# A change to a kernel

A Trainium2 kernel in raw Bass. Each change is traced through the code before it is run; then its result is given, and at the end why.

## The inputs

From the reference program:

~~~python
D_MODEL = 1024
BATCH = 1
SEQ = 256
DEPTH = 2
GRID_W = 64
CTX_LEN = 256
HEAD_DIM = 64
ATTN_HEADS = 8
KV_HEADS = 2
Q_PER_KV = ATTN_HEADS // KV_HEADS
ATTN_WIDTH = ATTN_HEADS * HEAD_DIM
KV_WIDTH = KV_HEADS * HEAD_DIM
WINDOW = 128
BLOCK = 128
FOURIER_GROUPS = 4
FOURIER_GROUP_DIM = 64
FOURIER_WIDTH = FOURIER_GROUPS * FOURIER_GROUP_DIM
CONV_GROUPS = 4
CONV_WIDTH = 256
CONV_TAPS = 3
MIX_WIDTH = ATTN_WIDTH + FOURIER_WIDTH + CONV_WIDTH
PROJ_SIZES = (ATTN_WIDTH, KV_WIDTH, KV_WIDTH, ATTN_WIDTH,
              FOURIER_WIDTH, FOURIER_WIDTH,
              CONV_WIDTH, CONV_WIDTH, CONV_WIDTH, CONV_WIDTH)
PROJ_WIDTH = 2 * ATTN_WIDTH + 2 * KV_WIDTH + 2 * FOURIER_WIDTH + 4 * CONV_WIDTH
ROPE_FREQS = HEAD_DIM // 4
ROPE_BASE = 10000.0
NORM_EPS = 1e-6
N_EVEN = (DEPTH + 1) // 2
N_ODD = DEPTH // 2
N_MOD = 9
D_FF = 2816
EPS = 1e-6
DA_HEADS = 4
DA_HD = 64
DA_VD = 2 * DA_HD
ML_HEADS = 4
ML_QK = 64
ML_V = 128
ML_CONV = 3
GLA_HEADS = 4
GLA_K = 128
CHUNK = 64
def setup_inputs(seed=0):
    out = dict(first_inputs(seed))
    for name, value in second_inputs(seed + 1).items():
        if name != "x":
            out[name + "_2"] = value
    return out
def setup_inputs(seed=0):
    import zlib
    import numpy as np
    out = dict(_drawn_inputs(seed))
    spreads = {}
    factors = {'b_mod': 3.092,
     'sink': 21.561,
     'conv_b': 8.0,
     'mlstm_conv_b_2': 3.831,
     'mlstm_norm_g_2': 3.322}
    for name, (base, spread) in spreads.items():
        noise = np.random.default_rng([zlib.crc32(name.encode()), seed]).standard_normal(out[name].shape)
        drawn = base * np.exp(spread * noise) if base else spread * noise
        out[name] = jnp.asarray(drawn.astype(out[name].dtype))
    for name, factor in factors.items():
        out[name] = (out[name] * factor).astype(out[name].dtype)
    return out
~~~

## The kernel

This version passes the check below. Parts that the changes do not touch are left out, as marked.

~~~python
import math
from contextlib import ExitStack
import numpy as np
import concourse.bass as bass
from concourse import mybir
F32 = mybir.dt.float32
U32 = mybir.dt.uint32
F32R = mybir.dt.float32r
ALU = mybir.AluOpType
ACT = mybir.ActivationFunctionType
AX = mybir.AxisListType
P = 128
D = 1024
KC = D // P
SEQ = 256
CTX = 256
NT = SEQ + CTX
# ... lines 18 to 35 left out
STAGE = 2
RING = 4
# ... lines 38 to 40 left out
SEG = 256
FIRST = 2 * D // SEG
# ... lines 43 to 88 left out
CONST_COLS = {}
_at = 0
for _n, _a in CONST.items():
    CONST_COLS[_n] = (_at, _a.shape[1])
    _at += _a.shape[1]
CONST_W = _at
KEPT_W = CONST_COLS["mmask"][0]
class Phase:
    def __init__(self, kind, rises, **kw):
        self.kind, self.rises, self.kw, self.start = kind, rises, kw, {}
    def at(self, name, k=0):
        return self.start.get(name, 0) + k
# ... lines 101 to 115 left out
def plan():
    ph = []
    def add(kind, rises, **kw):
        ph.append(Phase(kind, rises, **kw))
# ... lines 120 to 126 left out
    def gemm(w, col0, n, evac, tok=(0, NT), src="h", ks=(KC,), row0=0, fed=True, peel=False, sumsq=None, hper=0, order=tuple(range(KC)), rises=None, **kw):
        per = 2 if evac == "tok" else len(ks)
        r = gemm_rises(n, per, evac, fed, sumsq, (tok[1] - tok[0]) // SEQ)
        for name, count in (rises or {}).items():
            r[name] = r.get(name, 0) + count
        host = None
        if hper:
            host, hosted = take(hper * (n // 4))
# ... lines 135 to 142 stand in the diff
            r.update({"t_ready": KC, "hi_ready": KC, "h_ready": KC})
        else:
            r["normed"] = KC * (nt // SEQ)
        add("norm", r, mode=mode, nt=nt, n=n, **kw)
    out_rises = {"hi_ready": KC, "h_ready": KC, "w_hi": LEAD, "w_ready": LEAD}
    queue = [dict(block=b, l=l, seg0=0, segs=(3, 9)[b] * D // SEG) for b in range(2) for l in range(DEPTH)]
# ... lines 149 to 167 stand in the diff
            gemm(("w_in", l), 1792, 8, "copy", dst=14, fed=False, hper=4)
            modvec(0, 0, (1,))
            modvec(0, 1, (0,))
        else:
            gemm(("w_in", l), 0, 4, "copy", tok=(0, nt), dst=0, extra="post_c",
                 rises={"rstd_ready": 1, "added": 4, "presq": 3, "pre_added": 2})
# ... lines 174 to 189 left out
        if both:
            gemm(("w_out", l), 0, 4, "post", tok=(0, nt), dst=0, l=l, sumsq="y", hper=4, order=OUT_ORDER, clear=True, adds=4,
                 rises={"sq_used": 4, "sums_clear": 1})
            host, hosted = take(4)
            add("cross", {**hosted, "unit_done": 4, "w_hi": 4, "w_ready": 4, "x_done": 4, **{f"bank_free{b}": 2 for b in range(4)}, "sq_ready": 8, "sq_used": 6,
                          "ms_sum": 3, "rms_ready": 3, "diag_ready": 3, "rstd_ready": 2, "added": 4, "presq": 4, "pre_added": 2, **HALF_H}, l=l, host=host)
        else:
            gemm(("w_out", l), 0, 4, "post", tok=(0, nt), dst=0, l=l, sumsq="y", hper=2, order=OUT_ORDER, clear=True, adds=4, extra="sum_ctx2", norm=(2, 0), first=-3, done=(0, 0, 0),
                 rises={"sq_used": 4, "sums_clear": 1, "ms_sum": 1, "rms_ready": 1, "diag_ready": 1, "rstd_ready": 1, "presq": 4, "pre_added": 2, "t_ready": 2})
            gemm(("w_out", l), 512, 4, "post", tok=(0, nt), dst=4, l=l, sumsq="y", order=OUT_ORDER, clear=False, adds=3, extra="pre_ctx2", norm=(2, 0),
                 first=1, done=(2, 0, 0), rises={"sq_used": 3, "t_ready": 6, "hi_ready": 8, "h_ready": 8})
            add("mask", {})
    for l in range(DEPTH):
        last = l == DEPTH - 1
# ... lines 204 to 267 left out
def build_program(nc, t, const, out):
    phases, total = plan()
    seen = {}
    with ExitStack() as stack:
# ... lines 272 to 282 left out
        def over(name, base, at, shape, dt=F32):
            return nc.alloc_sbuf_tensor_at(name, shape, dt, offset=base_of[base] + 4 * at)
        resid = over("resid", "resid", 0, [P, KC, NT])
# ... lines 286 to 293 left out
        scr = over("scr", "scr", 0, [P, 2 * RING * KC * P])
        modw = over("modw", "modw", 0, [P, 2, KC, SEG])
        deep = over("deep", "modw", 0, [P, DEEP, KC, P])
        first_w = [modw[:, n] for n in range(2)] + [over(f"first_w{n}", "big", (n - 2) * KC * SEG, [P, KC, SEG]) for n in range(2, FIRST)]
# ... lines 298 to 308 left out
        cst = sb("cst", [P, KEPT_W + CONST_COLS["mmask"][1]])
        rows1 = sb("rows1", [120, P])
# ... lines 311 to 316 left out
        ps = stack.enter_context(nc.psum_tensor("ps", [P, 8, BANK], F32))
        epsc = sb("epsc", [P, 1])
        work = vtok[:, :, :].rearrange("p a d -> p (a d)")
        sq = work[:, 0:1024].rearrange("p (s n) -> p s n", n=NT)
        sqsum, diag = work[:, 1024:1536], work[:, 1536:2048]
# ... lines 322 to 326 left out
        def rstd_of(v):
            return ps[:, 6 + v, 0:SEQ]
        ones = sb("ones", [P, SEQ])
        wfbd = over("wfbd", "wfbd", 0, [P, 4, P])
# ... lines 331 to 333 left out
        small = sb("small", [P, 256])
# ... lines 335 to 339 left out
        def S(name):
            if name not in sems:
                sems[name] = stack.enter_context(nc.semaphore(name))
            return sems[name]
        def up(ins, name, times=1, by=1):
            seen[name] = seen.get(name, 0) + times * by
            return ins.then_inc(S(name), by)
        def C(name):
            a, n = CONST_COLS[name]
            a = KEPT_W if name == "wmask" else a
            return cst[:, a:a + n]
# ... lines 351 to 356 left out
        first_full = [S(f"first_full{s}") for s in range(FIRST)]
        ident = C("ident")
        ropeC, ropeS = C("rope")[:, 0:SEQ], C("rope")[:, SEQ:2 * SEQ]
        dftn = C("dftn").rearrange("p (t c n) -> p t c n", t=2, c=2)
        wmask = [C("wmask")[:, 3 * P:7 * P], C("wmask")[:, 0:4 * P]]
# ... lines 362 to 364 left out
        onesPP = ones[:, 0:P]
        xstage = vtok[:, :, :]
# ... lines 367 to 370 left out
        def weight(key):
            w = t[key[0]]
            for i in key[1:]:
                w = w[i]
            return w
        def evacuated(eng, p):
            for b in range(8):
                if p.at(f"bank_free{b}"):
                    eng.wait_ge(S(f"bank_free{b}"), p.at(f"bank_free{b}"))
# ... lines 380 to 382 left out
        def turns(eng, n, step, peel=False):
            full = n // step
            if peel and n % step == 0:
                full -= 1
            if full > 1:
                with eng.Fori(0, full) as i:
                    yield i, range(step), full
            elif full == 1:
# ... lines 391 to 404 stand in the diff
            v = u - first_deep
            return deep[:, v % DEEP], deep_full[v % DEEP], i * (16 * turn // DEEP) + (16 * (v // DEEP) + 16), DEEP
        def splits(p, i, j, rounds):
            k = p.kw
            for s in range(k["per"]):
                x = j * k["per"] + s + LEAD
                if rounds > 1 or k["fed"] or i * k["step"] * k["per"] + x < k["n"] * k["per"]:
                    yield x
        def vectors(eng, rows, parts):
            k = 0
            for name, n in parts:
# ... lines 416 to 441 stand in the diff
            eng.dma_start(sinkb[:, :], t["sink"].partition_broadcast(P)).then_inc(S("consts_in"), 16)
# ... lines 443 to 448 stand in the diff
                for d in range(2):
                    at = 3072 + 8 * g + 4 * d
                    eng.dma_start(wgate[:, :, 64 * g + 32 * d:64 * g + 32 * d + 4], evw[:, :, at:at + 4],
# ... lines 452 to 458 left out
        ROWS1 = (("c", 8), ("c_ctx", 8), ("c_2", 8), ("c_ctx_2", 8), ("g_pre", 16), ("g_post", 16), ("norm_g_2", 48), ("final_g_2", 8))
# ... lines 460 to 465 left out
        def sp_segment(eng, p, i, per_turn, x):
            m = p.kw["host"] or p.kw
            blk, l = m["block"], m["l"]
            w = (t["w_mod"], t["ada_w_2"])[blk][l].rearrange("(k p) n -> p k n", p=P)
            b = (t["b_mod"], t["ada_b_2"])[blk]
            par = x % 2
            cols = bass.ds((i * per_turn + (m["seg0"] + x)) * SEG, SEG)
            before = p.at(f"mod_sum{par}") + x // 2
            if before or not isinstance(i, int):
                eng.wait_ge(S(f"mod_sum{par}"), i * (per_turn // 2) + before)
            eng.dma_start(modw[:, par], w[:, :, cols]).then_inc(mod_full[par], 16)
            eng.dma_start(modb[0:2, par, :], b[l:l + 1, cols].broadcast_to([2, SEG])).then_inc(mod_full[par], 16)
        def sp_mask(eng, p):
            eng.wait_ge(S("negmax_ready"), p.at("negmax_ready"))
            a, n = CONST_COLS["mmask"]
            eng.dma_start(C("mmask"), const[:, a:a + n]).then_inc(S("smalls_in"), 16)
        def sp_four(eng, p, w, cols, segments=False):
            w3 = w.rearrange("(k p) n -> p k n", p=P)
            for n, col in enumerate(cols):
                u = p.at("unit_done", n)
                slot, full, _, again = arrival(u)
                eng.wait_ge(S("w_ready"), u - again + 1)
                eng.dma_start(slot[:, :, :], w3[:, 0:KC, col:col + P]).then_inc(full, 16)
# ... lines 489 to 491 left out
        def sp_cross(eng, p):
            sp_four(eng, p, weight(("w_out", p.kw["l"])), [(4 + n) * P for n in range(4)], True)
            for a in range(2):
                eng.dma_start(big3[:, 8 + 4 * a:12 + 4 * a, SEQ:NT], t["ctx_2"][a * P:(a + 1) * P, :]
                              .rearrange("p (c n) -> p c n", n=SEQ)).then_inc(S("tokens_in"), 16)
        def sp_head(eng, p):
# ... lines 498 to 503 stand in the diff
                eng.wait_ge(S("mod_rows"), total["mod_rows"])
            for i, js, _ in turns(eng, k["n"], step):
                for j in js:
# ... lines 507 to 514 stand in the diff
                        elif k["evac"] == "tok":
                            col = i * (4 * P) + (k["col0"] + (2 * j + s) * P)
                        else:
# ... lines 518 to 525 stand in the diff
        def sp_store(eng, p):
            for tile in range(2):
                for half in range(2):
                    eng.wait_ge(S("out_sb"), 2 * tile + half + 1)
# ... lines 530 to 532 left out
        mm, tr = nc.tensor.matmul, nc.tensor.transpose
        def pe_setup(eng, p):
            eng.wait_ge(S("rows_in"), 16 * (len(ROWS1) + 1))
            up(tr(ps[:, 0, 0:120], rows1[:, :], ident[0:120, 0:120]), "rows_T")
        def pe_load(eng, p):
            eng.wait_ge(S("tokens_in"), 32)
            eng.wait_ge(S("rows_sb"), 1)
# ... lines 540 to 543 left out
        def pe_rows(eng, p, i, per_turn, x, rounds):
            m = p.kw["host"] or p.kw
            par = x % 2
            eng.wait_ge(mod_full[par], i * (16 * per_turn) + (16 * (p.at("mod_rows") - FIRST) + 32 * (x // 2) + 32))
# ... lines 548 to 561 left out
        def pe_first(eng, p):
# ... lines 563 to 566 left out
            def rows(n):
                eng.wait_ge(first_full[n], 16)
                if n >= 2:
                    eng.wait_ge(S(f"mod_sum{n % 2}"), n // 2)
                for k in range(KC):
                    j = k % 4
                    last = mm(ps[32 * j:32 * j + 32, n % 2, 0:SEG], svec[:, 0, k, :], first_w[n][:, k, :], start=k < 4, stop=k >= 4)
                up(last, "mod_rows")
            def cols(n):
                eng.wait_ge(S(f"mod_sum{n % 2}"), n // 2 + 1)
                if n >= 2:
                    eng.wait_ge(S("mod_kept"), n - 1)
# ... lines 579 to 599 stand in the diff
            nt = p.kw["nt"]
            for name in ("mod_sum1", "mod_kept"):
                if p.at(name):
                    eng.wait_ge(S(name), p.at(name))
            halves = [slice(v * SEQ, (v + 1) * SEQ) for v in range(nt // SEQ)]
            eng.wait_ge(S("sq_used"), p.at("sq_used"))
            for v, cols in enumerate(halves):
                pe_half_sums(v, [sqsum[:, cols]], True, False)
            for v, cols in enumerate(halves):
                eng.wait_ge(S("sq_half"), p.at("sq_half", v + 1 - len(halves)))
# ... lines 610 to 614 left out
        def pe_half_sums(v, parts, first, final):
            for a in range(2):
                for n, part in enumerate(parts):
                    last = mm(half_sums(v)[:, a * 64:(a + 1) * 64], part[:, a * P:(a + 1) * P], ones[:, 0:64],
                              start=first and a + n == 0, stop=final and n == len(parts) - 1, skip_group_check=True)
            return last
        def pe_post_sums(eng, p, v, used, ready, k):
            eng.wait_ge(S("sq_used"), used)
            pe_half_sums(v, [sqsum[:, v * SEQ:(v + 1) * SEQ]], True, False)
            eng.wait_ge(S("sq_ready"), ready)
# ... lines 625 to 630 left out
        def pe_half_rstd(eng, p, v, k):
            eng.wait_ge(S("diag_ready"), p.at("diag_ready", k))
            up(mm(rstd_of(v), onesPP, diag[:, v * SEQ:(v + 1) * SEQ], start=True, stop=True), "rstd_ready")
        W_X = (("hi", "hi"), ("hi", "lo"), ("lo", "hi"))
        def pe_cross(eng, p):
            u0 = p.at("unit_done")
            w_part, x_part = {"hi": w_hi, "lo": w_lo}, {"hi": h_hi, "lo": h_lo}
            for half in range(2):
                cols = slice(half * SEQ, (half + 1) * SEQ)
                for k in range(4):
                    if half == 0:
                        pe_rows(eng, p, 0, 4, k, 1)
                        eng.wait_ge(S("w_ready"), u0 + k + 1)
                    eng.wait_ge(S(f"bank_free{k}"), p.at(f"bank_free{k}", half))
# ... lines 645 to 660 left out
        def pe_head(eng, p):
            u0 = p.at("unit_done")
            w_part, x_part = {"hi": w_hi, "lo": w_lo}, {"hi": h_hi, "lo": h_lo}
            for half in (1, 0):
                cols = slice(half * SEQ, (half + 1) * SEQ)
                for q in range(2):
                    bank = 2 * q + 1 - half
                    eng.wait_ge(S(f"bank_free{bank}"), p.at(f"bank_free{bank}"))
# ... lines 669 to 687 left out
        def pe_extra(eng, p, j):
            what = p.kw["extra"]
            if what == "post_c" and j == 0 or what == "pre_c" and j == 0 and p.kw["first"] == 0:
                eng.wait_ge(S("diag_ready"), p.at("diag_ready"))
# ... lines 692 to 702 left out
        def pe_gemm(eng, p):
            k = p.kw
            a, b = k["tok"]
            ks, u0, per, step, evac = k["ks"], p.at("unit_done"), k["per"], k["step"], k["evac"]
# ... lines 707 to 709 left out
            def weights(i, u):
                eng.wait_ge(S("w_ready"), i * (step * per) + (u + 1))
# ... lines 712 to 719 left out
            def product(i, j, rounds):
                for s, kc in enumerate(ks):
                    u = u0 + j * per + s
                    weights(i, u)
                    if s == 0:
                        eng.wait_ge(S(f"bank_free{j}"), p.at(f"bank_free{j}") + i)
# ... lines 726 to 732 left out
            def product_pair(i, rounds):
                for j in range(2):
                    weights(i, u0 + j)
                    eng.wait_ge(S(f"bank_free{j}"), p.at(f"bank_free{j}") + i)
# ... lines 737 to 742 left out
            def token_pair(i, j, rounds):
# ... lines 744 to 747 left out
                for tile in range(TT):
                    bank = 2 * j + tile // 2
                    if tile % 2 == 0:
                        eng.wait_ge(S(f"bank_free{bank}"), p.at(f"bank_free{bank}") + i)
                    for c in range(KC):
                        for wp, xp in W_X:
                            last = mm(ps[:, bank, (tile % 2) * SEQ:(tile % 2) * SEQ + SEQ], x_part[xp][:, c, tile * P:(tile + 1) * P],
# ... lines 755 to 761 stand in the diff
                        pe_rows(eng, p, i, k["hper"], x, rounds)
                    if evac == "tok":
                        token_pair(i, j, rounds)
                    elif paired and j < 2:
# ... lines 766 to 773 left out
        def pe_store(eng, p):
            eng.wait_ge(S("normed"), p.at("normed"))
            for tile in range(2):
                for half in range(2):
                    for c in range(4):
                        last = tr(ps[:, 2 * tile + half, c * P:(c + 1) * P], hT[:, half * 4 + c, tile * P:(tile + 1) * P], ident)
                    up(last, "out_T")
        chain = {"dve": 0, "act": 0, "pool": 0}
        act = nc.scalar.activation
        def alink(ins):
            chain["act"] += 1
# ... lines 785 to 790 stand in the diff
            for blk in range(2):
# ... lines 792 to 811 stand in the diff
            if p.at("sq_used") + j >= 2:
# ... lines 813 to 820 stand in the diff
                eng.wait_ge(S("t_ready"), p.at("t_ready", 2 * q + 2))
                eng.wait_ge(S("mod_ready"), p.at("mod_ready", q + 1))
                for c in (2 * q, 2 * q + 1):
                    for v in range(2):
                        cols = slice(v * SEQ, (v + 1) * SEQ)
# ... lines 826 to 830 left out
        def act_norm(eng, p):
# ... lines 832 to 845 left out
        def half_roots(v):
            return small[:, 204 + 2 * v:206 + 2 * v], small[:, 208 + 2 * v:210 + 2 * v]
        def act_half_root(eng, p, v, k):
            eng.wait_ge(S("ms_sum"), p.at("ms_sum", k))
            up(act(half_roots(v)[0], half_sums(v)[:, 0:2 * 64:64], ACT.Sqrt, scale=1.0 / D, bias=epsc[:, :]), "rms_ready")
# ... lines 851 to 858 left out
        def act_cross(eng, p):
            l, u0, used = p.kw["l"], p.at("unit_done"), p.at("sq_used")
            def keep(half, k):
                cols = slice(half * SEQ, (half + 1) * SEQ)
                eng.wait_ge(S("unit_done"), u0 + k + 1) if half else eng.wait_ge(S("x_done"), p.at("x_done", k + 1))
                if half == 0:
                    eng.wait_ge(S("sq_used"), used + k - 1)
                elif k >= 2:
                    eng.wait_ge(S("sq_used"), used + k + 2)
# ... lines 868 to 893 left out
        def act_head(eng, p):
# ... lines 895 to 930 left out
        def act_split(eng, u, i=0, turn=0, rounds=1):
            slot, full, arrived, _ = arrival(u, i, turn)
# ... lines 933 to 936 left out
        def act_feed(eng, p, units=range(LEAD)):
# ... lines 938 to 941 left out
        def act_presplit(eng, p):
# ... lines 943 to 952 left out
        def act_gemm(eng, p):
# ... lines 954 to 956 left out
            u0, per, step, evac = p.at("unit_done"), k["per"], k["step"], k["evac"]
# ... lines 958 to 960 left out
            for i, js, rounds in turns(eng, k["n"], step, peel=k["peel"]):
                for j in js:
# ... lines 963 to 975 left out
                    if evac == "swiglu" and j % 2 == 0:
                        eng.wait_ge(S("unit_done"), i * turn + (u0 + j + 1))
                        eng.wait_ge(S(f"bank_free{j + 1}"), p.at(f"bank_free{j + 1}") + i)
# ... lines 979 to 991 left out
                    elif k["sumsq"] and i * step + j == k["n"] - 1:
                        act(small[:, 212:213], epsc[:, :], ACT.Sqrt)
                        eng.wait_ge(S("sq_used"), p.at("sq_used", j + 4 - 1))
                        for v in range(n // SEQ):
                            if (v + 1) * SEQ < n:
                                eng.wait_ge(S("half_evac"), p.at("half_evac", v + 1))
                            else:
                                eng.wait_ge(S(f"bank_free{j}"), p.at(f"bank_free{j}") + i + 1)
                            act_square_half(resid[:, KC - 1, v * SEQ:(v + 1) * SEQ], v)
                    elif k["sumsq"]:
                        eng.wait_ge(S(f"bank_free{j}"), p.at(f"bank_free{j}") + i + 1)
# ... lines 1003 to 1025 left out
        def dve_setup(eng, p):
            for z in (svec[:, :, :, :], wfbd[:, :, :], modb[:, :, :], wgate[:, :, :], gateb[:, :], wlr[:, :, :]):
                V.memset(z, 0.0).then_inc(S("zeroed"), 1)
            V.memset(epsc[:, :], EPS).then_inc(S("eps_set"), 1)
            link(V.memset(ones[:, :], 1.0))
            eng.wait_ge(S("rows_T"), 1)
# ... lines 1032 to 1040 stand in the diff
            up(V.tensor_tensor(modr[:, par, :], ps[:, 4 + par, 0:SEG], modb[:, par, :], ALU.add), f"mod_sum{par}", rounds)
        def dve_cols(eng, p, i, per_turn, x, rounds):
            m = p.kw["host"] or p.kw
            flat = modT[2 * m["block"] + m["l"]][:, :, :].rearrange("p c v -> p (c v)")
# ... lines 1045 to 1048 left out
        def dve_first(eng, p):
            eng.wait_ge(S("rows_T"), 2)
            up(V.tensor_copy(cols2[:, :], ps[:, 4, 0:47]), "rows_sb")
# ... lines 1052 to 1055 left out
            def rows(n):
                seg = FIRST_ORDER[n]
                eng.wait_ge(S("mod_rows"), n + 1)
                up(V.tensor_tensor(modr[:, n % 2, :], ps[:, n % 2, 0:SEG], first_b[2 * seg // FIRST][:, seg % (FIRST // 2), :], ALU.add), f"mod_sum{n % 2}")
            def cols(n):
                seg = FIRST_ORDER[n]
# ... lines 1062 to 1069 left out
            def scaled(*chunks):
                for c in chunks:
                    up(V.tensor_tensor(mixT[:, c, :].rearrange("p (v n) -> p v n", v=2), resid[:, c, :].rearrange("p (v n) -> p v n", v=2),
                                       ps[:, 6:8, 0:SEQ], ALU.mult), "t_ready")
            def low(*chunks):
                for c in chunks:
                    dve_low(eng, p, c, c, NT)
            rows(0)
# ... lines 1078 to 1102 stand in the diff
        def dve_modvec(eng, p):
            blk, l = p.kw["block"], p.kw["l"]
            m = 2 * blk + l
# ... lines 1106 to 1121 left out
            eng.wait_ge(S("mod_ready"), p.at("mod_ready", 1))
        def dve_norm(eng, p):
            nt, mode = p.kw["nt"], p.kw["mode"]
            halves = [slice(v * SEQ, (v + 1) * SEQ) for v in range(nt // SEQ)]
# ... lines 1126 to 1129 left out
            def scaled(c):
                if c >= 3:
                    eng.wait_ge(S("h_ready"), p.at("h_ready", c - 2))
                for v, cols in enumerate(halves):
                    if c == 0:
                        eng.wait_ge(S("rstd_ready"), p.at("rstd_ready", v + 1))
                    last = V.scalar_tensor_tensor(tnorm[:, c % 3, cols], resid[:, c, cols], modA[m][:, 2 * p.kw["n"] if p.kw["block"] else 0, c, v:v + 1],
                                                  rstd_of(v), ALU.mult, ALU.mult)
                up(last, "t_ready")
# ... lines 1139 to 1151 left out
            for c in range(KC):
                for v, cols in enumerate(halves):
                    if c == 0:
                        eng.wait_ge(S("rstd_ready"), p.at("rstd_ready", v + 1))
# ... lines 1156 to 1158 left out
        def dve_half_diag(eng, p, v, k):
            rms, inv = half_roots(v)
            eng.wait_ge(S("rms_ready"), p.at("rms_ready", k))
            link(V.reciprocal(inv, rms))
            up(V.tensor_tensor(diag[:, v * SEQ:(v + 1) * SEQ].rearrange("p (a n) -> p a n", n=P), ident.unsqueeze(1).broadcast_to([P, 2, P]),
                               inv.unsqueeze(2).broadcast_to([P, 2, P]), ALU.mult), "diag_ready")
# ... lines 1165 to 1176 left out
        def dve_pre_half(eng, p, v, m, n, after_first=None):
# ... lines 1178 to 1262 left out
        def dve_split(eng, u, i=0, turn=0, rounds=1):
            eng.wait_ge(S("w_hi"), i * turn + (u + 1))
            up(V.tensor_tensor(w_lo[:, u % RING], arrival(u)[0], w_hi[:, u % RING].bitcast(F32), ALU.subtract), "w_ready", rounds)
        def dve_feed(eng, p, units=range(LEAD)):
# ... lines 1267 to 1275 left out
        def dve_gemm(eng, p):
# ... lines 1277 to 1279 left out
            u0, per, step, evac = p.at("unit_done"), k["per"], k["step"], k["evac"]
            turn = per * step
            def evacuate(i, j, rounds):
                if evac == "post" or evac in ("copy", "swiglu") and (j % 2) != (evac == "swiglu"):
                    return
                eng.wait_ge(S("unit_done"), i * turn + (u0 + j * per + per))
                if evac == "swiglu":
                    eng.wait_ge(S(f"bank_free{j - 1}"), p.at(f"bank_free{j - 1}") + i + 1)
# ... lines 1288 to 1291 left out
                    eng.wait_ge(S(f"bank_free{j}"), p.at(f"bank_free{j}") + i + 1)
# ... lines 1293 to 1310 left out
            for i, js, rounds in turns(eng, k["n"], step, peel=k["peel"]):
                for j in js:
                    seg = hosted(p, j, js)
# ... lines 1314 to 1329 left out
        def pool_sums(eng, p, n, items, step):
            if p.at("ms_sum"):
                eng.wait_ge(S("ms_sum"), p.at("ms_sum"))
            up(nc.gpsimd.memset(sqsum[:, :], 0.0), "sums_clear")
            eng.wait_ge(S("sums_clear"), p.at("sums_clear", 1))
            for i, js, rounds in turns(eng, items - 1, step):
                for j in js:
                    eng.wait_ge(S("sq_ready"), i * step + (p.at("sq_ready") + j + 1))
                    if p.at("sq_used") + j:
                        eng.wait_ge(S("sq_used"), i * step + (p.at("sq_used") + j))
                    up(nc.gpsimd.tensor_tensor(sqsum[:, 0:n], sqsum[:, 0:n], sq[:, j % 2, 0:n], ALU.add), "sq_used", rounds)
# ... lines 1341 to 1349 stand in the diff
                eng.wait_ge(S("sq_used"), used)
            up(nc.gpsimd.tensor_tensor(sqsum[:, cols], sqsum[:, cols], sq[:, slot, cols], ALU.add), "sq_used")
        def pool_pairs(eng, p):
# ... lines 1353 to 1357 left out
        def pool_cross(eng, p):
# ... lines 1359 to 1365 left out
        def pool_head(eng, p):
            pool_pairs(eng, p)
        def pool_gemm(eng, p):
            k = p.kw
            if k["evac"] == "post":
# ... lines 1371 to 1373 left out
                if k["clear"]:
                    eng.wait_ge(S("unit_done"), p.at("unit_done", 1))
                    eng.wait_ge(S("ms_sum"), p.at("ms_sum"))
                    up(nc.gpsimd.memset(sqsum[:, :], 0.0), "sums_clear")
                    eng.wait_ge(S("sums_clear"), p.at("sums_clear", 1))
# ... lines 1379 to 1396 left out
        def conv3(x, y, taps, w, bias, sets, done=None):
# ... lines 1398 to 1402 left out
            ins = G.tensor_tensor(y[:, :, 0:SEQ - 1], y[:, :, 0:SEQ - 1], tap2[:, :, 1:SEQ], ALU.add)
# ... lines 1404 to 1496 left out
        def act_gates(eng, p):
# ... lines 1498 to 1501 left out
        def act_mix1(eng, p):
# ... lines 1503 to 1519 left out
            def exps(n):
# ... lines 1521 to 1524 left out
                up(act(probs[:, n % 4, 0:kt * P], ps[:, n % 4, 0:kt * P], ACT.Exp, bias=nm[:, n:n + 1], scale=HD ** -0.5,
                       accum_out=rsum[:, n:n + 1]), "probs_raw")
# ... lines 1527 to 1619 left out
        def pool_mix1(eng, p):
# ... lines 1621 to 1890 left out
        def dve_even(eng, p):
# ... lines 1892 to 1930 left out
            def weighted(j):
                eng.wait_ge(S("decay"), p.at("decay", j + 1))
                eng.wait_ge(S("qk_done"), p.at("qk_done", j // 2 + 1))
                diagonal, full, across = decay_parts(j)
# ... lines 1935 to 1992 left out
        def pool_even(eng, p):
# ... lines 1994 to 2085 left out
        def act_decay_gates(eng, p):
# ... lines 2087 to 2112 left out
        def act_odd(eng, p):
# ... lines 2114 to 2127 left out
            for h in range(GLA_HEADS):
                eng.wait_ge(S("o_done"), p.at("o_done", 2 * h + 2))
                for a in range(2):
                    up(act(big3[:, 20 + h, a * SEQ:a * SEQ + SEQ], ps[:, h, a * SEQ:a * SEQ + SEQ], ACT.Square,
                           accum_out=ssq[:, 2 * h + a:2 * h + a + 1]), "att_sq")
# ... lines 2133 to 2216 left out
        def pool_odd(eng, p):
            evacuated(eng, p)
            up(G.memset(amask, 0.0), "masked")
        def run(eng, stages):
            for p in phases:
                if p.kind in stages:
# ... lines 2223 to 2229 stand in the diff
        @block.tensor
        def _(eng):
            run(eng, {"setup": pe_setup, "cross": pe_cross, "head": pe_head, "load": pe_load, "first": pe_first, "norm": pe_norm, "gemm": pe_gemm,
# ... lines 2233 to 2239 stand in the diff
            run(eng, {"setup": dve_setup, "cross": dve_cross, "head": dve_head, "load": dve_load, "first": dve_first, "presplit": dve_presplit, "rotary": dve_rotary, "rows": dve_rows_of_gates, "decay_gates": dve_decay_gates, "modvec": dve_modvec, "norm": dve_norm,
                      "gemm": dve_gemm, "mix1": dve_mix1, "even": dve_even, "odd": dve_odd, "store": dve_store})
    for name, n in total.items():
        assert seen.get(name, 0) == n, (name, seen.get(name, 0), n)
INPUTS = ["x", "c", "ctx", "c_ctx", "w_mod", "b_mod", "g_pre", "g_post", "w_in", "w_out", "sink", "w_fourier", "conv_w",
# ... lines 2245 to 2269 left out
def kernel(**inputs):
# ... lines 2271 to 2279 left out
    const = nc.dram_tensor("in_const", (P, CONST_W), F32, kind="ExternalInput").ap()
# ... lines 2281 to 2284 left out
~~~

## The check

Each version is built for the chip and then run in the instruction-level simulator with its race detector on. The run must end, and the outputs must be finite and agree with the reference within bounds. A version can fail by a data race, a semaphore race, a deadlock, NaN or inf, wrong values, a read of memory that it has not written, or a refusal by the build. The simulator fills memory that was never written with NaN and refuses most reads of bytes that still belong to an earlier tile. The race detector takes semaphore waits and drains, with what follows from them, as order. Queue order serves between TensorE's matmuls and transposes, except in the row-tile case below; on another engine it does not order a compute instruction's write after an earlier compute instruction's read, whatever the distance. It also counts as data races, when nothing orders them, two engines on one PSUM bank and 32-partition quadrant, reads included; two matmuls from different row tiles of one tiling mode into one bank and quadrant; and two Pool instructions in which different Q7 cores both read or both write the same 16 partitions, the cores being counted from each operand's start partition. A wait on an engine's compute instruction covers its earlier compute instructions. Most reads of SBUF or PSUM bytes last written under another tensor's name are refused, padding included.

## Change 1, to the kernel above

~~~diff
--- before.py
+++ after.py
@@ -135,8 +135,6 @@
             r.update(hosted)
         add("gemm", r, hper=hper, host=host, order=order, w=w, col0=col0, n=n, evac=evac, tok=tok, src=src, ks=ks,
             per=per, step=2 if evac == "tok" else 4, row0=row0, fed=fed, peel=peel or not fed or sumsq == "resid", sumsq=sumsq, **kw)
-    def squares(nt):
-        add("squares", {"sq_ready": KC - 1, "sq_used": KC - 1, "sums_clear": 1, "sq_half": nt // SEQ}, nt=nt)
     def norm(mode, nt, n=0, **kw):
         r = {name: nt // SEQ for name in ("ms_sum", "rms_ready", "diag_ready", "rstd_ready")}
         if mode == "pre":
@@ -149,19 +147,18 @@
     def opening():
         queue[0]["seg0"] += FIRST
         add("first", {"mod_rows": FIRST, "mod_cols": FIRST, "mod_sum0": FIRST // 2, "mod_sum1": FIRST // 2, "mod_kept": FIRST,
-                      "rows_T": 1, "rows_sb": 1, "mod_ready": FIRST // 2, "ms_sum": 2, "rms_ready": 2, "diag_ready": 2, "rstd_ready": 2,
+                      "rows_T": 1, "rows_sb": 1, "mod_ready": FIRST // 2, "rstd_ready": 2,
                       "t_ready": KC, "hi_ready": KC, "h_ready": KC, "w_hi": LEAD, "w_ready": LEAD})
     def modvec(block, l, parts=(0,), which=(0, 1)):
         add("modvec", {"mod_ready": 1}, block=block, l=l, parts=parts, which=which)
     add("setup", {"rows_T": 1, "rows_sb": 1, "s_ready": 2})
-    add("load", {"tokens_T": 8, **{f"bank_free{b}": 1 for b in range(8)}})
-    squares(NT)
+    add("load", {"tokens_T": KC, "rms_ready": 2, "diag_ready": 2, **{f"bank_free{b}": 1 for b in range(8)}})
     for l in range(DEPTH):
         both = l < DEPTH - 1
         nt = NT if both else SEQ
         if l == 0:
             opening()
-            gemm(("w_in", l), 0, 4, "copy", dst=0, hper=2)
+            gemm(("w_in", l), 0, 4, "copy", dst=0, hper=2, offset=1, paired=False)
             gemm(("w_in", l), 512, 4, "copy", dst=4, hper=2)
             gemm(("w_in", l), 1024, 6, "copy", dst=8, hper=4)
             add("gates", {"gates_done": 1}, nt=nt)
@@ -391,14 +388,10 @@
                 yield 0, range(step), 1
             if n - full * step:
                 yield full, range(n - full * step), 1
-        def pairs(eng, segs):
-            yield 0, 1
-            with eng.Fori(1, segs // 2) as i:
-                yield i, segs // 2 - 1
         def hosted(p, j, js):
             k = p.kw
             every = k["step"] // k["hper"] if k["hper"] else 0
-            return j // every if every and len(js) == k["step"] and j % every == 0 else None
+            return j // every if every and len(js) == k["step"] and j % every == k.get("offset", 0) else None
         def arrival(u, i=0, turn=0):
             if u < first_deep:
                 return stage[:, u % STAGE], w_full[u % STAGE], i * (16 * turn // STAGE) + (16 * (u // STAGE) + 16), STAGE
@@ -416,26 +409,49 @@
                 eng.dma_start(rows[k:k + n, :], t[name]).then_inc(S("rows_in" if rows is rows1 else "consts_in"), 16)
                 k += n
         def sp_setup(eng, p):
-            vectors(eng, rows1, ROWS1)
-            eng.dma_start(ident, const[:, 0:P]).then_inc(S("rows_in"), 16)
             for i, n in enumerate(("x", "ctx")):
                 eng.dma_start(xstage[:, 2 * i:2 * i + 2, :], t[n].rearrange("(a p) d -> p a d", p=P)).then_inc(S("tokens_in"), 16)
+            w = t["w_mod"][0].rearrange("(k p) n -> p k n", p=P)
+            def segment(n):
+                seg = FIRST_ORDER[n]
+                eng.dma_start(first_w[n][:, :, :], w[:, :, seg * SEG:(seg + 1) * SEG]).then_inc(first_full[n], 16)
+            segment(0)
             eng.wait_ge(S("zeroed"), ZEROED)
             for n in range(2):
                 cols = slice(n * FIRST // 2 * SEG, (n + 1) * FIRST // 2 * SEG)
                 eng.dma_start(first_b[n][0:2, :, :].rearrange("p s n -> p (s n)"), t["b_mod"][0:1, cols].broadcast_to([2, FIRST // 2 * SEG])
                               ).then_inc(S("first_bias"), 16)
-            w = t["w_mod"][0].rearrange("(k p) n -> p k n", p=P)
-            for n, seg in enumerate(FIRST_ORDER):
-                eng.dma_start(first_w[n][:, :, :], w[:, :, seg * SEG:(seg + 1) * SEG]).then_inc(first_full[n], 16)
-            w = weight(("w_in", 0)).rearrange("(k p) n -> p k n", p=P)
+            for n in range(1, FIRST):
+                segment(n)
             for u in range(STAGE):
-                slot, full, _, _ = arrival(u)
-                eng.dma_start(slot[:, :, :], w[:, 0:KC, u * P:(u + 1) * P]).then_inc(full, 16)
-            eng.dma_start(cst[:, P:KEPT_W], const[:, P:KEPT_W]).then_inc(S("tables_in"), 16)
-            eng.dma_start(C("wmask"), const[:, CONST_COLS["wmask"][0]:]).then_inc(S("tables_in"), 16)
-            for g in range(2):
-                eng.dma_start(wfbd[64 * g:64 * g + 64, :, 64 * g:64 * g + 64], t["w_fourier"][g]).then_inc(S("tables_in"), 16)
+                sp_first_unit(eng, phases_of_first(), u)
+        def phases_of_first():
+            return [(q, j) for q in [q for q in phases if q.kind == "gemm"][:4] for j in range(q.kw["n"])]
+        def sp_first_unit(eng, units, u):
+            q, j = units[u]
+            w = weight(q.kw["w"]).rearrange("(k p) n -> p k n", p=P)
+            slot, full, _, _ = arrival(u)
+            col = q.kw["col0"] + j * P
+            eng.dma_start(slot[:, :, :], w[:, 0:KC, col:col + P]).then_inc(full, 16)
+        def sp_first_gemms(eng):
+            units = phases_of_first()
+            def segments_of(u):
+                q, j = units[u]
+                first = j - j % 4
+                x = hosted(q, j - first, range(first, min(first + 4, q.kw["n"])))
+                if x is not None:
+                    sp_segment(eng, q, j // 4, q.kw["hper"], x)
+            for u in range(STAGE, len(units)):
+                if u == STAGE:
+                    segments_of(1)
+                eng.wait_ge(S("w_ready"), u - STAGE + 1)
+                sp_first_unit(eng, units, u)
+                if u == STAGE + 1:
+                    segments_of(3)
+                if u >= 7:
+                    segments_of(u - 3)
+            for u in range(len(units) - 3, len(units)):
+                segments_of(u)
         FIRST_ORDER = [n // 2 + FIRST // 2 * (n % 2) for n in range(FIRST)]
         def act_loads(eng):
             vectors(eng, rows2, ROWS2)
@@ -443,6 +459,10 @@
         def sp_mix1(eng, p):
             if not p.kw["both"]:
                 return
+            eng.dma_start(cst[:, P:KEPT_W], const[:, P:KEPT_W]).then_inc(S("tables_in"), 16)
+            eng.dma_start(C("wmask"), const[:, CONST_COLS["wmask"][0]:]).then_inc(S("tables_in"), 16)
+            for g in range(2):
+                eng.dma_start(wfbd[64 * g:64 * g + 64, :, 64 * g:64 * g + 64], t["w_fourier"][g]).then_inc(S("tables_in"), 16)
             eng.dma_start(dlam[:, :], t["diff_lambda_2"].partition_broadcast(P)).then_inc(S("smalls_in"), 16)
             evw = t["even_w_in_2"][0].rearrange("(k p) n -> p k n", p=P)
             for g in range(2):
@@ -498,6 +518,10 @@
             sp_four(eng, p, weight(p.kw["w"]), [(n // 2) * P + (n % 2) * D_FF for n in range(4)])
         def sp_gemm(eng, p):
             k = p.kw
+            if k["w"] == ("w_in", 0):
+                if k["col0"] == 0:
+                    sp_first_gemms(eng)
+                return
             w, ks, u0, per, step = weight(k["w"]), k["ks"], p.at("unit_done"), k["per"], k["step"]
             w3 = w.rearrange("(k p) n -> p k n", p=P)
             if u0 == first_deep:
@@ -507,8 +531,7 @@
                     for s in range(per):
                         u = u0 + j * per + s
                         slot, full, _, again = arrival(u)
-                        if u >= STAGE:
-                            eng.wait_ge(S("w_ready"), i * (step * per) + (u - again + 1))
+                        eng.wait_ge(S("w_ready"), i * (step * per) + (u - again + 1))
                         rows = slice(k["row0"], k["row0"] + KC)
                         if k["evac"] == "swiglu":
                             col = i * (2 * P) + (k["col0"] + (j // 2) * P + (j % 2) * D_FF)
@@ -518,8 +541,7 @@
                             col = i * (4 * P) + (k["col0"] + j * P)
                             first = k["row0"] + sum(ks[:s])
                             rows = slice(first, first + ks[s])
-                        if u >= STAGE:
-                            eng.dma_start(slot[:, 0:rows.stop - rows.start, :], w3[:, rows, bass.ds(col, P)]).then_inc(full, 16)
+                        eng.dma_start(slot[:, 0:rows.stop - rows.start, :], w3[:, rows, bass.ds(col, P)]).then_inc(full, 16)
                     x = hosted(p, j, js)
                     if x is not None:
                         sp_segment(eng, p, i, k["hper"], x)
@@ -579,21 +601,13 @@
                 for c in range(2):
                     last = tr(ps[:, 2 + n % 2, c * P:(c + 1) * P], modr[:, n % 2, c * P:(c + 1) * P], ident)
                 up(last, "mod_cols")
-            halves = [slice(v * SEQ, (v + 1) * SEQ) for v in range(2)]
+            for v in range(2):
+                eng.wait_ge(S("diag_ready"), p.at("diag_ready"))
+                up(mm(rstd_of(v), onesPP, diag[:, v * SEQ:(v + 1) * SEQ], start=True, stop=True), "rstd_ready")
             rows(0)
             for n in range(1, FIRST):
                 rows(n)
                 cols(n - 1)
-                if n == 3:
-                    eng.wait_ge(S("sq_used"), p.at("sq_used"))
-                    for v in range(2):
-                        pe_half_sums(v, [sqsum[:, halves[v]]], True, False)
-                    for v in range(2):
-                        eng.wait_ge(S("sq_half"), p.at("sq_half", v - 1))
-                        up(pe_half_sums(v, [sq[:, (KC - 1) % 2, halves[v]]], False, True), "ms_sum")
-                if n == 4:
-                    for v in range(2):
-                        pe_half_rstd(eng, p, v, v + 1)
             cols(FIRST - 1)
             eng.wait_ge(S("mod_kept"), FIRST)
         def pe_norm(eng, p):
@@ -755,7 +769,7 @@
                                       w_part[wp][:, u % RING:u % RING + 2, c, :], start=c == 0 and wp == xp, stop=c == KC - 1 and wp == "lo")
                 up(last, "unit_done", rounds, by=2)
             for i, js, rounds in turns(eng, k["n"], step):
-                paired = evac != "tok" and per == 1 and len(js) >= 2
+                paired = k.get("paired", True) and evac != "tok" and per == 1 and len(js) >= 2
                 for j in js:
                     x = hosted(p, j, js)
                     if x is not None:
@@ -785,6 +799,8 @@
             ins.then_inc(S("act_chain"), 1)
             nc.scalar.wait_ge(S("act_chain"), chain["act"])
         def act_setup(eng, p):
+            vectors(eng, rows1, ROWS1)
+            eng.dma_start(ident, const[:, 0:P]).then_inc(S("rows_in"), 16)
             eng.wait_ge(S("zeroed"), ZEROED)
             eng.wait_ge(S("eps_set"), 1)
             eng.wait_ge(S("rows_sb"), 1)
@@ -792,20 +808,13 @@
                 up(act(svec[:, blk, :, 0:2], cols1[:, 16 * blk:16 * blk + 16].rearrange("p (v k) -> p k v", v=2), ACT.Silu), "s_ready")
             act_loads(eng)
         def act_load(eng, p):
-            for c in range(1, KC, 2):
-                eng.wait_ge(S("tokens_T"), p.at("tokens_T", c + 1))
-                up(act(resid[:, c, :], ps[:, c, :], ACT.Copy), f"bank_free{c}")
-        def act_squares(eng, p):
-            nt = p.kw["nt"]
-            eng.wait_ge(S("tokens_T"), p.at("tokens_T"))
-            for c in range(KC):
-                eng.wait_ge(S(f"bank_free{c}"), p.at(f"bank_free{c}"))
-                if c < KC - 1:
-                    act_square(eng, p, resid[:, c, 0:nt], 0, c, 1)
             act(small[:, 212:213], epsc[:, :], ACT.Sqrt)
-            eng.wait_ge(S("sq_used"), p.at("sq_used", KC - 2))
-            for v in range(nt // SEQ):
-                act_square_half(resid[:, KC - 1, v * SEQ:(v + 1) * SEQ], v)
+            eng.wait_ge(S("tokens_in"), 32)
+            for a, at in enumerate((0, 1024, 2048, 4096)):
+                last = act(scr[:, at:at + D], xstage[:, a, :], ACT.Square, accum_out=small[:, 192 + a:193 + a])
+                if a % 2:
+                    alink(last)
+                    up(act(half_roots(a // 2)[0], small[:, 191 + a:193 + a], ACT.Sqrt, scale=1.0 / D, bias=epsc[:, :]), "rms_ready")
         def act_square_half(src, v):
             up(act(sq[:, (KC - 1) % 2, v * SEQ:(v + 1) * SEQ], src, ACT.Square), "sq_half")
         def act_square(eng, p, src, i, j, rounds):
@@ -813,8 +822,6 @@
                 eng.wait_ge(S("sq_used"), i * 4 + (p.at("sq_used") + j - 1))
             up(act(sq[:, j % 2, 0:src.shape[-1]], src, ACT.Square), "sq_ready", rounds)
         def act_first(eng, p):
-            for v in range(2):
-                act_half_root(eng, p, v, v + 1)
             for q in range(FIRST // 2):
                 if q == FIRST // 2 - 1:
                     act_split(eng, 0)
@@ -1032,9 +1039,12 @@
             up(V.tensor_copy(cols1[:, :], ps[:, 0, 0:120]), "rows_sb")
             eng.wait_ge(S("rows_sb"), 1)
         def dve_load(eng, p):
-            for c in range(0, KC, 2):
+            for c in range(KC):
                 eng.wait_ge(S("tokens_T"), p.at("tokens_T", c + 1))
                 up(V.tensor_copy(resid[:, c, :], ps[:, c, :]), f"bank_free{c}")
+                if c == 5:
+                    for v in range(2):
+                        dve_half_diag(eng, p, v, v + 1)
         def dve_rows(eng, p, i, per_turn, x, rounds):
             par = x % 2
             eng.wait_ge(S("mod_rows"), i * per_turn + (p.at("mod_rows") + x + 1))
@@ -1078,25 +1088,15 @@
             for n in range(1, FIRST):
                 rows(n)
                 cols(n - 1)
-                if n == 3:
-                    for b in range(8):
-                        eng.wait_ge(S(f"bank_free{b}"), p.at(f"bank_free{b}"))
-                    for v in range(2):
-                        dve_half_diag(eng, p, v, v + 1)
-                if n == 4:
-                    eng.wait_ge(S("rstd_ready"), p.at("rstd_ready", 2))
-                    scaled(0, 1, 2, 3)
-                if n == 5:
-                    low(0, 1)
-                    scaled(4)
-                if n == 6:
-                    scaled(5)
-                    low(2, 3)
-                if n == 7:
-                    scaled(6, 7)
-                    low(4)
+                if n < 5:
+                    if n == 1:
+                        for b in range(8):
+                            eng.wait_ge(S(f"bank_free{b}"), p.at(f"bank_free{b}"))
+                        eng.wait_ge(S("rstd_ready"), p.at("rstd_ready", 2))
+                    scaled(2 * n - 2, 2 * n - 1)
+                else:
+                    low(2 * n - 10, 2 * n - 9)
             cols(FIRST - 1)
-            low(5)
             dve_split(eng, 0)
             low(6, 7)
             dve_feed(eng, p, range(1, LEAD))
@@ -1341,9 +1341,6 @@
         def pool_setup(eng, p):
             for n in range(2):
                 nc.gpsimd.memset(first_b[n][:, :, :], 0.0).then_inc(S("zeroed"), 1)
-        def pool_squares(eng, p):
-            eng.wait_ge(S("tokens_T"), p.at("tokens_T"))
-            pool_sums(eng, p, p.kw["nt"], KC, KC)
         def pool_add_square(eng, p, cols, slot, ready, used):
             eng.wait_ge(S("sq_ready"), ready)
             if used:
@@ -2223,7 +2220,7 @@
                     stages[p.kind](eng, p)
         @block.gpsimd
         def _(eng):
-            run(eng, {"cross": pool_cross, "head": pool_head, "squares": pool_squares, "setup": pool_setup, "gemm": pool_gemm, "mix1": pool_mix1, "even": pool_even, "odd": pool_odd})
+            run(eng, {"cross": pool_cross, "head": pool_head, "setup": pool_setup, "gemm": pool_gemm, "mix1": pool_mix1, "even": pool_even, "odd": pool_odd})
         @block.sync
         def _(eng):
             run(eng, {"setup": sp_setup, "mask": sp_mask, "cross": sp_cross, "head": sp_head, "mix1": sp_mix1, "gemm": sp_gemm, "store": sp_store})
@@ -2233,7 +2230,7 @@
                       "mix1": pe_mix1, "rows": pe_rows_of_gates, "decay_gates": pe_decay_gates, "even": pe_even, "odd": pe_odd, "store": pe_store})
         @block.scalar
         def _(eng):
-            run(eng, {"setup": act_setup, "cross": act_cross, "head": act_head, "load": act_load, "squares": act_squares, "first": act_first, "presplit": act_presplit, "gates": act_gates, "rows": act_rows_of_gates, "decay_gates": act_decay_gates, "norm": act_norm, "gemm": act_gemm,
+            run(eng, {"setup": act_setup, "cross": act_cross, "head": act_head, "load": act_load, "first": act_first, "presplit": act_presplit, "gates": act_gates, "rows": act_rows_of_gates, "decay_gates": act_decay_gates, "norm": act_norm, "gemm": act_gemm,
                       "mix1": act_mix1, "even": act_even, "odd": act_odd, "store": act_store})
         @block.vector
         def _(eng):
~~~

### Trace

1. The diff, in order:
- `squares` phase removed. `first` no longer raises `ms_sum`, `rms_ready` or `diag_ready`; `load` raises `rms_ready` 2 and `diag_ready` 2.
- The first gemm gets `offset=1, paired=False`. `pairs` is removed and `hosted` uses the offset.
- `sp_setup`: row vectors and ident move to the ACT queue, segment 0 goes earlier, and units load through `sp_first_unit`. `sp_first_gemms` issues the units and segments of four gemms.
- `sp_mix1`: receives the table, `wmask` and `wfbd` DMAs.
- `sp_gemm`: returns early for `("w_in", 0)` and loses its `u >= STAGE` tests.
- `pe_first`: rstd matmuls into banks 6 and 7 move to the front.
- `act_load`: squares of `xstage` into `scr`, sums in `small` 192..195, roots in `half_roots`.
- `act_squares` and the roots in `act_first` go. `dve_load` copies all eight banks and writes `diag` at `c == 5`.
- `dve_first` is reordered. `pool_squares` is removed, and the tables of `run` are adjusted.

2. Counts. `load` raises `rms_ready` twice (a=1 and a=3) and `diag_ready` twice (v=0, 1). `bank_free0..7` rise once each, all on DVE. `first` raises `rstd_ready` twice. `t_ready`: `scaled(2 * n - 2, 2 * n - 1)` for n=1..4 gives chunks 0..7, eight rises. `low` gives 0,1 at n=5, 2,3 at n=6, 4,5 at n=7, then 6,7. With FIRST = 2·1024/256 = 8 these match.

3. Unit order in `sp_first_gemms`. The gemms have 4, 4, 6 and 8 units, 22 in all. Gemm 0 hosts at j=1,3 (`every` = 2, offset 1), units 1 and 3. Gemm 1 hosts at units 4 and 6, gemm 2 at 8..11, gemm 3 at units 14..21. The loop calls `segments_of(1)` at u=2, `segments_of(3)` at u=3, then u-3 from u=7 (4) to u=21 (18), and the tail does 19, 20, 21. Each hosted unit is visited once. Is SP stuck at u=2? `segments_of(1)` waits for `mod_sum0` from `first`, which needs only segments issued in setup. The wait `w_ready` 1 needs unit 0, also issued. No cycle appears there.

4. ACT's new squares. The sources `xstage[:, a, :]` are covered by `eng.wait_ge(S("tokens_in"), 32)`. The outputs start at 0, 1024, 2048 and 4096, each 1024 wide, inside 2·4·8·128 = 8192 columns. For a=1 `alink(last)` waits on the chain, and that wait covers a=0, so `small[:, 192:194]` is complete before the root reads it. For a=3 the same holds for 194:196. Outputs are 204:206 and 206:208. The scrap bytes are only written under `scr`; if they serve as split-weight slots, the slots are first written by `act_split` on ACT after the link, or by `dve_split` after `w_hi`. The declarations of those slots are left out.

5. Where does `diag` lie? `work = vtok[:, :, :].rearrange("p a d -> p (a d)")` and `diag = work[:, 1536:2048]`. `xstage = vtok[:, :, :]` is the same tensor. Setup fills `xstage[:, 2 * i:2 * i + 2, :]` from `"(a p) d -> p a d"` of 1024-wide tokens, so each `a` spans 1024 columns. Flat columns 1536:2048 are therefore token tile 1, features 512..1023, that is chunks 4, 5, 6 and 7 of that tile.

6. Which half lands where? `dve_half_diag` writes `diag[:, v * SEQ:(v + 1) * SEQ]`. For v=0 that is flat 1536:1792, chunks 4 and 5 of tile 1. For v=1 it is 1792:2048, chunks 6 and 7 of tile 1.

7. Who still reads those bytes? `pe_load` transposes the staged tokens to `ps[:, c, :]`, raising `tokens_T` KC = 8 times; its inner lines are left out, but DVE copies `ps[:, c, :]` after `tokens_T` c+1, so rise c+1 finishes chunk c for all tokens. Trips on DVE: c=0 waits 1, c=4 waits 5, c=5 waits 6. Then `if c == 5` writes both halves of `diag`. With six rises, chunks 0..5 have been transposed. The v=0 write is covered. Chunks 6 and 7 finish only at rises 7 and 8, which DVE awaits at c=6 and c=7, after the v=1 write.

8. Does another wait close this? `dve_half_diag` waits for `rms_ready` 1 or 2. Those come from ACT's `act_load`, which waits for `tokens_in` and its own chain and no longer for `tokens_T`. `rms_ready` 2 thus orders ACT's own reads of `xstage` before the write, but says nothing of PE. The removed code had this order: `act_squares` and `pool_squares` waited for `tokens_T`, and `dve_first` waited for all eight `bank_free` before its diagonal. The new `bank_free` wait stands in `dve_first` at n=1, after the write. The PE reads of tile 1, chunks 6 and 7, and DVE's write to the same SBUF bytes are unordered. The engines run independently, as the Trainium skill's big-picture page says, so only a semaphore gives that order.

9. Rstd banks. `pe_first` now waits for `diag_ready` 2 and writes banks 6 and 7, while DVE copies those banks only at c=6 and c=7, after raising `diag_ready`. Is `bank_free6/7` awaited first? Lines 563 to 566 at the start of `pe_first` are left out and may hold that wait, so this place stays undecided.

10. Remaining places. Semaphores `ms_sum` and `sq_used` now start later phases at 0; the Pool clear still waits for `unit_done`, which follows the rstd matmuls that read `diag`. The moved table loads come before `mix1`'s own loads on SP; their consumers are left out. `low` on DVE and the hi parts on ACT keep their chunk order.

11. Weighing. The `diag` v=1 write against the transposes of chunks 6 and 7 is missing an order on every schedule, and it comes in the load phase, earlier than anything else. In time ACT's squares probably finish later than the transposes, so values may come out right, but a detector that follows semaphores would report it. The bank 6/7 question, if open, is the same class. The forecast is a data race.

Verdict before the run: it fails with a data race (chance of passing: 7 in 100).

### Result

The version failed with a data race.

~~~text
RaceCondition: Single-core race (core 0)
WRITE(vtok_51) without proper synchronization with prior op READ(vtok_51) which is PE instruction #27, but this WRITE is only synchronized with PE instructions through #25.
Prior Instruction I-2197 :  PE Matmult out=[dt.float32@ps_set+3200:[[4096, 128], [1, 128]]] in=[dt.float32@cst_set:[[3712, 128], [1, 128]], dt.float32@vtok_51_set+1792:[[4096, 128], [1, 128]]] start_tensor_calc=True stop_tensor_calc=True is_transpose=True tile_size=(128, 128) tile_position=(0, 0) 
Current Instruction I-14166 : DVE TensorTensor wait:S[dve_chain]>=3 out=[dt.float32@vtok_51_set+1792:[[4096, 128], [1, 256]]] in=[dt.float32@cst_set:[[3712, 128], [0, 2], [1, 128]], dt.float32@small_set+210:[[256, 128], [1, 2], [0, 128]]] op=AluOpType.mult  update:S[diag_ready]++1
~~~

## Trying a fix

Step 7 found it. I-14166 writes `vtok_51_set+1792`, the v=1 half of `diag`; I-2197, PE #27, transposes those bytes, while DVE is synchronized only through #25. The v=1 write needs rise 8 of `tokens_T`; at `c == 7` it also follows the bank 6 and 7 copies.

~~~diff
--- before.py
+++ after.py
@@ -1043,7 +1043,6 @@
                 eng.wait_ge(S("tokens_T"), p.at("tokens_T", c + 1))
                 up(V.tensor_copy(resid[:, c, :], ps[:, c, :]), f"bank_free{c}")
-                if c == 5:
-                    for v in range(2):
-                        dve_half_diag(eng, p, v, v + 1)
+                if c in (5, 7):
+                    dve_half_diag(eng, p, c // 6, c // 6 + 1)
         def dve_rows(eng, p, i, per_turn, x, rounds):
             par = x % 2
~~~

The v=0 half keeps its place after rise 6, and the v=1 half now follows rise 8, so every transpose of its bytes is awaited. `diag_ready` still rises twice, and its second rise now comes after the copies out of banks 6 and 7, which settles step 9. No wait forms a cycle. What remains is a fault that the first one hid: the moved table loads, the scrap in `scr`, or the reordered segments, whose consumers are partly left out. Chance of passing: 77 in 100.

The patched version passed the check.

The run confirms that the split call ends the reported race and that the check finds nothing else; it was not run on a chip. The patch cures the fault: the v=1 half gives up its overlap with the transposes of chunks 6 and 7. The inner lines of `pe_load` are left out, so the place of rise 8 is inferred from DVE's wait before it copies bank 7. The message agrees with that reading: one transpose in setup and four for each of chunks 0 to 5 end at PE #25. PE #27 then reads chunk 6 of tile 1, the first 128 of the 256 columns written. The printed lines show no further place to mend. The moved table loads, `scr` and the segment order passed only together, and no run tested any of them alone.

## Why change 1 failed

An engine may overwrite bytes that another engine reads only once the semaphore counts it has awaited cover the last of those reads, directly or through waits of other engines. The check's statement on order and the Trainium skill's big-picture page give this rule. In the earlier kernel each `bank_free` followed a `tokens_T` wait, so awaiting all eight covered every transpose. A chip is exposed too: a late transpose would read diagonal values as tokens. Whether the timing there ever allows it is not run.

The trace in hindsight. The forecast was right. Steps 5 to 8 decided it and hold: the alias, the split between the halves, the count awaited at `c == 5`, and the missing PE wait behind `rms_ready`.

Step 4's account of later writers of `scr` rested on undeclared slots. Step 9 rested on the left-out start of `pe_first`, and step 10 on unseen table consumers.

The first result does not settle step 9 for the failing version. In the patched version printed lines close the doubt: DVE copies banks 6 and 7 before the second rise of `diag_ready`, and `pe_first` waits for that rise before its matmuls into them.

To carry over. When a write into a buffer that aliases staged input moves earlier, map its columns back to the staged chunks and check that the waits already made, directly or through other engines, cover every earlier read of those chunks, the writing engine's own included. When the producer feeding that write is replaced, list the waits that the old producer carried.
